# A change to a kernel

A Trainium2 kernel in raw Bass. Each change is traced through the code before it is run; then its result is given, and at the end why.

## The inputs

From the reference program:

~~~python
D_MODEL = 1024
BATCH = 1
SEQ = 1024
DEPTH = 1
MEM_LEN = 256
EPS = 1e-6
ROPE_BASE = 10000.0
RET_HEADS = 8
RET_QK_WIDTH = D_MODEL // 2
RET_V_WIDTH = D_MODEL
RET_DK = RET_QK_WIDTH // RET_HEADS
RET_DV = RET_V_WIDTH // RET_HEADS
CHUNK = 128
S5_WIDTH = D_MODEL
S5_GROUP = 16
S5_GROUPS = S5_WIDTH // S5_GROUP
S5_STATE = 64
D_MIX = RET_V_WIDTH + S5_WIDTH
IN_COLS = 2 * RET_QK_WIDTH + 2 * RET_V_WIDTH + 2 * S5_WIDTH
SPLITS = (RET_QK_WIDTH, 2 * RET_QK_WIDTH, 2 * RET_QK_WIDTH + RET_V_WIDTH,
          2 * RET_QK_WIDTH + 2 * RET_V_WIDTH, 2 * RET_QK_WIDTH + 2 * RET_V_WIDTH + S5_WIDTH)
XA_HEADS = 4
XA_DH = D_MODEL // XA_HEADS
MIX_WIDTH = D_MODEL
N_MIXERS = 4
GROUP_WIDTH = MIX_WIDTH // N_MIXERS
HEADS_PER_GROUP = 4
HEAD_DIM = GROUP_WIDTH // HEADS_PER_GROUP
SGU_CHUNK = 128
SC_WIDTH = 3
DN_CONV_WIDTH = 4
DN_CHUNK = 64
GLA_CHUNK = 64
GLA_GATE_RANK = 16
GLA_GATE_TEMP = 16.0
D_FF = ((8 * D_MODEL // 3 + 255) // 256) * 256
_G = GROUP_WIDTH
def setup_inputs(seed=0):
    out = dict(first_inputs(seed))
    for name, value in second_inputs(seed + 1).items():
        if name != "x":
            out[name + "_2"] = value
    return out
def setup_inputs(seed=0):
    import zlib
    import numpy as np
    out = dict(_drawn_inputs(seed))
    spreads = {}
    factors = {'ret_gn_g': 3.233,
     's5_a_re': 8.0,
     's5_b_re': 3.42,
     's5_b_im': 3.397,
     's5_c_re': 3.347,
     's5_c_im': 3.45,
     's5_glu_w': 2.692,
     's5_glu_b': 8.0,
     'norm2_g': 8.0,
     'norm_mem_g': 8.0}
    for name, (base, spread) in spreads.items():
        noise = np.random.default_rng([zlib.crc32(name.encode()), seed]).standard_normal(out[name].shape)
        drawn = base * np.exp(spread * noise) if base else spread * noise
        out[name] = __import__('jax').numpy.asarray(drawn.astype(out[name].dtype))
    for name, factor in factors.items():
        out[name] = (out[name] * factor).astype(out[name].dtype)
    return out
~~~

## The kernel

This version passes the check below. Parts that the changes do not touch are left out, as marked.

~~~python
import math
from contextlib import ExitStack
import numpy as np
import concourse.bass as bass
from concourse import mybir
F32 = mybir.dt.float32
F32R = mybir.dt.float32r
I32 = mybir.dt.int32
ALU = mybir.AluOpType
ACT = mybir.ActivationFunctionType
AX = mybir.AxisListType
P = 128
D = 1024
L = 1024
TT = L // P
KT = D // P
MEM = 256
EPS = 1e-6
HALF = 512
RH, RDK, RDV = 8, 64, 128
SG, SP_, SN = 64, 16, 64
SC = 8
NCH = L // SC
# ... lines 24 to 38 left out
for later, earlier, total in (e.split() for e in (
        "gt s5b_t 16, pre s5b_mm 16, cum s5y_t 8, tr s5y_mm 8, a s5y_tt 8, kv s5_bt_t 16, q_t sg_mm 8, av sg_t 8,"
        "turn s5_r 1, gtc s5b_ut 16, ex s5y_ut 8, ln s5y_yo 8, ee s5_bt 16, trc s5_cp 8, q sg_gl 8, zs sg_root 8,"
        "root sg_hi 9, hi s5_act 4, zero s5_prm 1, ab s5b_s 16, la s5b_ur 16, kg s5y_ur 8, at s5y_ys 16, s s5_xpw 16,"
# ... lines 43 to 89 left out
def build(nc, I, out):
# ... lines 91 to 100 left out
    toep_d = scratch("toep_d", (P, SC, SG * SP_))
# ... lines 102 to 133 left out
        def by(self, n):
            self.count += n
            return self.hw, n
# ... lines 137 to 151 left out
    X = at("X", "x", 0, [P, TT, D])
    OP_HI = at("OP_HI", "ophi", 0, [P, KT, L], F32R)
    OP_LO = at("OP_LO", "oplo", 0, [P, KT, L], F32R)
    W_HI = at("W_HI", "whi", 0, [P, 2, KT, HALF], F32R)
    W_LO = at("W_LO", "wlo", 0, [P, 2, KT, HALF], F32R)
    RAW = at("RAW", "raw", 0, [P, 2, 4, HALF])
# ... lines 158 to 160 left out
    st = at("st", "small", 0, [P, 64])
# ... lines 162 to 185 left out
    gemms, blocks, halves = {}, [], []
    raw_total = [0, 0]
    count = [0]
    def add_gemm(name, weight, col_blocks, major, tiles, row0=0, engine="act"):
        g = Gemm()
        g.name, g.major, g.tiles, g.engine = name, major, tiles, engine
# ... lines 192 to 194 left out
        for segs in col_blocks:
            b = len(blocks)
            width = sum(n for _, n in segs)
            if major == "tok":
                units = [(b, t, 0, width) for t in range(tiles)]
            else:
                step = min(HALF, tiles)
                units = [(b, c, h, step) for c in range(width // P) for h in range(tiles // step)]
            g.units += units
            count[0] += len(units)
            blocks.append((width, count[0]))
            for half in range(2):
                r = len(halves)
                raw_total[r % 2] += 16 * len(segs)
                halves.append((weight, row0 + half * HALF, segs, b, half, raw_total[r % 2], width))
        g.end = count[0]
        gemms[name] = g
    def cols(a, b):
        return [[(c, min(HALF, b - c))] for c in range(a, b, HALF)]
    w_in, w_out = I["w_in"][0], I["w_out"][0]
    add_gemm("xk", I["xa_wk"][0], cols(0, D), "ch", MEM)
    add_gemm("xv", I["xa_wv"][0], cols(0, D), "tok", MEM // P)
    add_gemm("u", w_in, cols(3072, 4096), "tok", TT)
    add_gemm("qk", w_in, cols(0, 1024), "tok", TT)
    add_gemm("v", w_in, cols(1024, 2048), "tok", TT)
    add_gemm("gret", w_in, cols(2048, 3072), "ch", L)
    add_gemm("gs5", w_in, cols(4096, 5120), "ch", L)
    add_gemm("glu", I["s5_glu_w"][0], cols(0, D), "ch", L)
    add_gemm("out_ret", w_out, cols(0, D), "tok", TT, row0=0, engine="dve")
    add_gemm("out_s5", w_out, cols(0, D), "tok", TT, row0=D, engine="dve")
    add_gemm("xq", I["xa_wq"][0], cols(0, D), "ch", L)
    add_gemm("xo", I["xa_wo"][0], cols(0, D), "tok", TT, engine="dve")
    w_in2 = I["w_in_2"][0]
    add_gemm("ptok", w_in2, [[(0, 512)], [(2048, 264), (3080, 16)], [(2312, 512)], [(2824, 256), (3096, 256)]],
             "tok", TT)
    add_gemm("pch", w_in2, cols(512, 2048), "ch", L)
    add_gemm("out2", I["w_out_2"][0], cols(0, D), "tok", TT, engine="dve")
    raw_in = [sem("raw_in0"), sem("raw_in1")]
    w_split = sem("w_split")
    w_hi = sem("w_hi")
    mm_done = sem("mm_done")
    bank_act = sem("bank_act")
    bank_dve = sem("bank_dve")
    ost_out = [sem(f"ost_out{i}") for i in range(4)]
    act_total, dve_total = [0], [0]
    for g in gemms.values():
        g.free0_act, g.free0_dve = act_total[0], dve_total[0]
        (act_total if g.engine == "act" else dve_total)[0] += len(g.units)
        g.free1_act, g.free1_dve = act_total[0], dve_total[0]
    issued = [0]
    def sp_weights(sp, upto):
        alone(sp_weights_steps(sp, upto, 0))
    def sp_weights_steps(sp, upto, block0):
        while issued[0] < min(upto, len(halves)):
            r = issued[0]
            yield 8 * (halves[r][3] - block0 - 2) + 0.05
            weight, row, segs, _, _, _, _ = halves[r]
            if r >= 2:
                sp.wait_ge(*w_split(r - 1))
            c = 0
            for c0, n in segs:
                sp.dma_start(RAW[:, r % 2, :, c:c + n],
                             weight[row:row + HALF, c0:c0 + n].rearrange("(k p) n -> p k n", p=P))\
                  .then_inc(*raw_in[r % 2].by(16))
                c += n
# ... lines 260 to 265 stand in the diff
            if b >= 2 and half == 0:
                pool.wait_ge(*mm_done(blocks[b - 2][1]))
            if b == gemms["out2"].first_block + 1 and half == 0:
                pool.wait_ge(*fin_g.lo(TT))
# ... lines 270 to 275 stand in the diff
    def pe_gemm(pe, name, ready=()):
        alone(pe_gemm_steps(pe, name, ready))
    def pe_gemm_steps(pe, name, ready=()):
        g = gemms[name]
        for s, v in ready:
            pe.wait_ge(*s(v))
        if g.engine == "act" and g.free0_dve:
            pe.wait_ge(*bank_dve(g.free0_dve))
        if g.engine == "dve" and g.free0_act:
            pe.wait_ge(*bank_act(g.free0_act))
        mine, base = (bank_act, g.free0_act) if g.engine == "act" else (bank_dve, g.free0_dve)
        last = -1
        for n, (b, a, h, width) in enumerate(g.units):
            yield n
            if b != last:
                pe.wait_ge(*w_split(2 * b + 2))
                last = b
            if base + n - 3 > 0:
                pe.wait_ge(*mine(base + n - 3))
            bank = (g.first + n) % 4
            slot = b % 2
            for i, (act_part, w_part) in enumerate(((OP_HI, W_HI), (OP_HI, W_LO), (OP_LO, W_HI))):
                for k in range(KT):
                    start, stop = i == 0 and k == 0, i == 2 and k == KT - 1
                    if g.major == "tok":
                        ins = nc.tensor.matmul(PS[:, bank, 0:width], act_part[:, k, a * P:(a + 1) * P],
                                               w_part[:, slot, k, 0:width], start=start, stop=stop)
                    else:
                        ins = nc.tensor.matmul(PS[:, bank, 0:width], w_part[:, slot, k, a * P:(a + 1) * P],
                                               act_part[:, k, h * HALF:h * HALF + width], start=start, stop=stop)
            ins.then_inc(*mm_done.by(1))
    stores = [0]
    def act_gemm_store(act, name, dst, func=ACT.Copy):
        alone(act_gemm_store_steps(act, name, dst, func))
    def act_gemm_store_steps(act, name, dst, func=ACT.Copy):
        g = gemms[name]
        for n, (b, a, h, width) in enumerate(g.units):
            yield n + 0.9
            s = stores[0]
            act.wait_ge(*mm_done(g.first + n + 1))
            if s >= 4:
                act.wait_ge(*ost_out[s % 4](16 * (s // 4)))
            act.activation(OST[:, s % 4, 0:width], PS[:, (g.first + n) % 4, 0:width], func)\
               .then_inc(*bank_act.by(1))
            act.wait_ge(*bank_act(g.free0_act + n + 1))
            places = dst(b - g.first_block, a, h, width)
            act.dma_start(places, OST[:, s % 4, 0:width]).then_inc(*ost_out[s % 4].by(16))
            stores[0] += 1
    store_ends, total = {}, 0
    for name in ("xk", "xv", "u", "qk", "v", "gret", "gs5", "xq", "ptok", "pch"):
        total += len(gemms[name].units)
        store_ends[name] = total
    def wait_stores(eng, name):
        n = store_ends[name]
        for i in range(4):
            if (n - i + 3) // 4 > 0:
                eng.wait_ge(*ost_out[i](16 * ((n - i + 3) // 4)))
    def dve_gemm_add(dve, name):
        g = gemms[name]
        for n, (b, a, h, width) in enumerate(g.units):
            c = (b - g.first_block) * HALF
            dve.wait_ge(*mm_done(g.first + n + 1))
            nc.vector.tensor_tensor(X[:, a, c:c + width], X[:, a, c:c + width],
                                    PS[:, (g.first + n) % 4, 0:width], ALU.add).then_inc(*bank_dve.by(1))
    sq_done, st_a, st_b = sem("sq_done"), sem("st_a"), sem("st_b")
    xn_full, xn_turned = sem("xn_full"), sem("xn_turned")
    op_hi_done, op_lo_done = sem("op_hi_done"), sem("op_lo_done")
    x_in, grow_in = sem("x_in"), sem("grow_in")
    norms = []
# ... lines 345 to 351 stand in the diff
        for t in range(tiles):
            if t == 0 or step:
                act.wait_ge(*ready[0](ready[1] + t * step))
# ... lines 355 to 362 stand in the diff
            .then_inc(*st_a.by(1))
        dve.wait_ge(*st_b(q + 1))
        return nc.vector.reciprocal(st[:, 24:24 + tiles], st[:, 16:16 + tiles])
    def dve_norm_split(dve, q, chain, tiles=TT):
        base = turned_base(q)
        chain(dve_norm_rstd(dve, q, tiles))
        dve.wait_ge(*grow_in(16 * (q + 1)))
        def lo(t):
            dve.wait_ge(*op_hi_done(base + t + 1))
            p = turn_bank(base + t)
            nc.vector.tensor_tensor(OP_LO[:, :, t * P:(t + 1) * P], PS_T(p),
                                    OP_HI[:, :, t * P:(t + 1) * P].bitcast(F32), ALU.subtract)\
                .then_inc(*op_lo_done.by(1))
        for t in range(tiles):
            if t >= 2:
                dve.wait_ge(*xn_turned(base + t - 1))
            nc.vector.scalar_tensor_tensor(XN[:, t % 2, :], X[:, t, :], st[:, 24 + t:25 + t], GROW[:, :],
                                           ALU.mult, ALU.mult).then_inc(*xn_full.by(1))
            if t:
                lo(t - 1)
        lo(tiles - 1)
    def turn_bank(n):
        return 4 + 2 * (n % 2)
    def PS_T(p):
        return PS[:, p:p + 2, :].rearrange("p b (c t) -> p (b c) t", t=P)
    def pe_norm(pe, q, tiles=TT):
        base = turned_base(q)
        if q == 0:
            pe.wait_ge(*consts_in(16))
        for t in range(tiles):
            pe.wait_ge(*xn_full(base + t + 1))
            if base + t >= 2:
                pe.wait_ge(*op_lo_done(base + t - 1))
            for c in range(KT):
                ins = nc.tensor.transpose(PS_T(turn_bank(base + t))[:, c, :], XN[:, t % 2, c * P:(c + 1) * P],
                                          ident)
            ins.then_inc(*xn_turned.by(1))
    def act_norm_hi(act, q, free=(), tiles=TT):
        base = turned_base(q)
        for s, v in free:
            act.wait_ge(*s(v))
        for t in range(tiles):
            act.wait_ge(*xn_turned(base + t + 1))
            act.activation(OP_HI[:, :, t * P:(t + 1) * P], PS_T(turn_bank(base + t)), ACT.Copy)\
               .then_inc(*op_hi_done.by(1))
    norms += [MEM // P, TT, TT, TT, TT, TT, TT]
    turned = [0, 1, 2, 4, 5]
    turned_by = {}
    def turned_base(q):
        return sum(norms[j] for j in turned if j < q)
    for q_ in range(7):
# ... lines 414 to 416 left out
    def sp_gain(sp, q, ready=()):
        for s, v in ready:
            sp.wait_ge(*s(v))
        row = I[gains[q]]
        row = row[0:1, :] if len(row.shape) == 2 else row.rearrange("(a n) -> a n", a=1)
        sp.dma_start(GROW[:, :], row.to_broadcast([P, D])).then_inc(*grow_in.by(16))
    PW = at("PW", "stage", 0, [32, 24, P])
    PRM = at("PRM", "stage", 12288, [P, 8, PAIRS])
    DD = at("DD", "stage", 13312, [SP_, SG, SP_])
    PLACE = at("PLACE", "stage", 17408, [SP_, P + SP_])
    DCOL = at("DCOL", "stage", 18432, [SP_, SG])
    A8T = at("A8T", "small", 1024, [P, 2, 2, PAIRS])
    BNAT = at("BNAT", "x", 0, [P, 2, PAIRS, SP_])
    T12 = at("T12", "x", 4096, [P, 2, 2, PAIRS, SP_])
    T34 = at("T34", "x", 12288, [P, 2, 2, PAIRS, SP_])
    CNAT = at("CNAT", "x", 20480, [P, 8, 2, SN])
    CP = at("CP", "x", 24576, [P, 2, PAIRS, SP_])
    RSB = at("RSB", "x", 28672, [P, SG * SP_])
    XPW = at("XPW", "ophi", 0, [P, 2, PAIRS, SC, SP_])
    CPW = at("CPW", "oplo", 0, [P, 2, PAIRS, SC, SP_])
    BT = at("BT", "whi", 0, [P, PAIRS, 2, P])
    ZER = at("ZER", "wlo", 0, [P, SG * SP_])
    CPB = at("CPB", "wlo", 4096, [P, 2, PAIRS, 2, SP_])
    s5_in = sem("s5_in")
    s5_small = sem("s5_small")
    s5_act = sem("s5_act")
    s5_prm_t = sem("s5_prm_t")
    s5_prm = sem("s5_prm")
    s5_cp_t = sem("s5_cp_t")
    s5_cp = sem("s5_cp")
    s5_xpw = sem("s5_xpw")
    s5_cpw = sem("s5_cpw")
    s5_dd = sem("s5_dd")
    s5_r = sem("s5_r")
    s5_rsb = sem("s5_rsb")
    s5_bt_t = sem("s5_bt_t")
    s5_bt = sem("s5_bt")
    s5_zero_out, s5_bt_out = sem("s5_zero_out"), sem("s5_bt_out")
    s5_out = sem("s5_out")
    PRE_LOADS = 12
    def sp_s5_tables(sp):
        loads = [
            (PW[:, 0, :], I["s5_a_re"][0].rearrange("(q b) s -> q (b s)", b=2)),
            (PW[:, 1, :], I["s5_a_im"][0].rearrange("(q b) s -> q (b s)", b=2)),
            (PW[:, 2, 0:2], I["s5_log_dt"].rearrange("a (q b) -> (a q) b", b=2)),
            (BNAT[0:P, 0, :, :], I["s5_b_re"][0].rearrange("(q b) s c -> (b s) q c", b=2)),
            (BNAT[0:P, 1, :, :], I["s5_b_im"][0].rearrange("(q b) s c -> (b s) q c", b=2)),
            (CNAT[:, :, 0, :], I["s5_c_re"][0].rearrange("(t g) c s -> (g c) t s", g=8)),
            (CNAT[:, :, 1, :], I["s5_c_im"][0].rearrange("(t g) c s -> (g c) t s", g=8)),
            (DCOL[:, :], I["s5_d"].rearrange("a (g c) -> (a c) g", c=SP_)),
            (PLACE[:, :], I["c_place"]),
        ]
        for dst, src in loads:
            sp.dma_start(dst, src).then_inc(*s5_in.by(16))
        sp_weights(sp, 2)
        sp.wait_ge(*s5_rsb(1))
        for i in range(SC - 1):
# ... lines 474 to 484 stand in the diff
    S5_STORES = 16 * (SC + 2)
    S5_LOADED = 16 * 9
    def reduce_angle(chain, angle, r, n):
        V = nc.vector
        chain(V.tensor_scalar(n, angle, 1.0 / TWO_PI, ROUND, ALU.mult, ALU.add))
        chain(V.tensor_scalar(n, n, ROUND, None, ALU.subtract))
        chain(V.scalar_tensor_tensor(r, n, -PI_A, angle, ALU.mult, ALU.add))
        chain(V.scalar_tensor_tensor(r, n, -PI_B, r, ALU.mult, ALU.add))
        chain(V.scalar_tensor_tensor(r, n, -PI_C, r, ALU.mult, ALU.add))
        chain(V.tensor_scalar(r, r, PI_SAFE, -PI_SAFE, ALU.min, ALU.max))
    def dve_s5_tables(dve, chain):
        V = nc.vector
        w = lambda k: PW[:, k, :]
        MUL, ADD, SUB = ALU.mult, ALU.add, ALU.subtract
        def tt(o, a, b, op):
            chain(V.tensor_tensor(o, a, b, op))
        V.memset(halfpi[:, :], math.pi / 2).then_inc(*s5_small.by(1))
        V.memset(ZER[:, :], 0.0).then_inc(*s5_rsb.by(1))
        V.memset(CPB[:, :, :, :, :], 0.0).then_inc(*s5_rsb.by(1))
        dve.wait_ge(*s5_in(S5_LOADED))
        dve.wait_ge(*s5_act(1))
        chain(V.tensor_copy(w(4).rearrange("q (b s) -> q b s", b=2), PW[:, 3, 0:2].unsqueeze(2).to_broadcast([32, 2, SN])))
        tt(w(5), w(0), w(4), MUL)
        tt(w(6), w(1), w(4), MUL)
        reduce_angle(chain, w(6), w(7), w(8))
        chain(V.scalar_tensor_tensor(w(9), w(7), -1.0, w(7), MUL, ALU.max))
        V.tensor_copy(w(10), w(9)).then_inc(*s5_small.by(1))
        dve.wait_ge(*s5_act(4))
        tt(w(14), w(11), w(13), MUL)
        tt(w(15), w(11), w(12), MUL)
        tt(w(3), w(0), w(0), MUL)
        tt(w(4), w(1), w(1), MUL)
        tt(w(3), w(3), w(4), ADD)
        chain(V.reciprocal(w(5), w(3)))
        chain(V.tensor_scalar(w(6), w(14), -1.0, None, ADD))
        tt(w(7), w(6), w(0), MUL)
        tt(w(8), w(15), w(1), MUL)
        tt(w(7), w(7), w(8), ADD)
        tt(w(16), w(7), w(5), MUL)
        tt(w(7), w(15), w(0), MUL)
        tt(w(8), w(6), w(1), MUL)
        tt(w(7), w(7), w(8), SUB)
        tt(w(17), w(7), w(5), MUL)
        re, im = 14, 15
        for k in range(3):
            tt(w(7), w(re), w(re), MUL)
            tt(w(8), w(im), w(im), MUL)
            tt(w(9), w(re), w(im), MUL)
            re, im = (18, 19) if k % 2 == 0 else (20, 21)
            tt(w(re), w(7), w(8), SUB)
            chain(V.tensor_scalar(w(im), w(9), 2.0, None, MUL))
# ... lines 536 to 552 left out
        for e in range(SC):
            j = SC - 1 - e
            chain(V.tensor_tensor(T12[:, 0], src, spread(fac[0]), MUL))
            chain(V.tensor_tensor(T12[:, 1], src, spread(fac[1]), MUL))
            V.tensor_tensor(XPW[:, 0, :, j, :], T12[:, 0, 0], T12[:, 1, 1], SUB).then_inc(*s5_xpw.by(1))
            V.tensor_tensor(XPW[:, 1, :, j, :], T12[:, 0, 1], T12[:, 1, 0], ADD).then_inc(*s5_xpw.by(1))
            dve.wait_ge(*s5_xpw(2 * e + 2))
            src, fac = XPW[:, :, :, j, :], (0, 1)
        dve.wait_ge(*s5_r(1))
        for half in range(2):
            V.tensor_copy(RSB[:, half * HALF:(half + 1) * HALF], PS[:, 4 + half, :]).then_inc(*s5_rsb.by(1))
    def pool_s5_tables(pool, chain):
# ... lines 565 to 571 left out
        for i in range(SC):
            G.tensor_tensor(T34[:, 0], src, spread(0), ALU.mult).then_inc(*s5_cpw.by(1))
            G.tensor_tensor(T34[:, 1], src, spread(6), ALU.mult).then_inc(*s5_cpw.by(1))
            pool.wait_ge(*s5_cpw(4 * i + 2))
            G.tensor_tensor(CPW[:, 0, :, i, :], T34[:, 0, 0], T34[:, 1, 1], ALU.subtract).then_inc(*s5_cpw.by(1))
            G.tensor_tensor(CPW[:, 1, :, i, :], T34[:, 0, 1], T34[:, 1, 0], ALU.add).then_inc(*s5_cpw.by(1))
            pool.wait_ge(*s5_cpw(4 * i + 4))
# ... lines 579 to 598 left out
    def pe_s5_tables(pe):
# ... lines 600 to 611 left out
        pe.wait_ge(*s5_xpw(2 * SC))
# ... lines 613 to 622 left out
        for half in range(2):
            T.matmul(PS[:, 4 + half, :], PLACE[:, 0:P],
                     DD[:, 32 * half:32 * half + 32, :].rearrange("p g c -> p (g c)"), start=True, stop=False)
# ... lines 626 to 631 left out
        ins.then_inc(*s5_r.by(1))
    SCAN = at("SCAN", "x", 0, [P, 2, PAIRS, NCH + 1])
    U8 = at("U8", "stage", 8192, [P, SC, P])
# ... lines 635 to 646 left out
    def sp_s5_in(sp):
# ... lines 648 to 650 left out
        for m in range(PARTS):
            if m % 2 == 0:
# ... lines 653 to 656 left out
                sp.dma_start(U8[:, :, :], u_d.rearrange("(n j) c -> n j c", j=SC)[:, :, q * P:(q + 1) * P])\
# ... lines 658 to 696 left out
    def dve_s5_in(dve):
        nc.vector.memset(SCAN[:, :, :, 0:1], 0.0).then_inc(*scan_step.by(1))
        def regroup(m):
# ... lines 700 to 702 left out
            half = U8[:, :, 64 * (m % 2):64 * (m % 2) + 64]
            nc.vector.tensor_copy(URq[:, :, :].rearrange("n g (j c) -> n g j c", j=SC),
                                  half.rearrange("n j (g c) -> n g j c", g=4)).then_inc(*s5b_ur.by(1))
# ... lines 706 to 731 left out
    UY = at("UY", "ophi", 0, [P, 2, SC, P])
    TY = at("TY", "ophi", 8192, [P, 2, SC, P])
    CY = at("CY", "ophi", 16384, [P, 2, 4, 2, P])
    UTy = at("UTy", "ophi", 24576, [P, 8, P])
    YS = at("YS", "ophi", 28672, [P, SC, 8, SP_])
    YO = at("YO", "oplo", 0, [P, KT, NCH, SC])
# ... lines 738 to 742 left out
    def sp_s5_y(sp):
        sp.wait_ge(*s5_zero_out(16 * (SC - 1)))
        sp.wait_ge(*mm_done(gemms["gs5"].end))
        for q in range(8):
# ... lines 747 to 750 left out
            sp.dma_start(UY[:, b], u_d.rearrange("(n j) c -> n j c", j=SC)[:, :, q * P:(q + 1) * P]).then_inc(*s.by(16))
            sp.dma_start(TY[:, b], toep_d[:, :, q * P:(q + 1) * P]).then_inc(*s.by(16))
            sp.dma_start(CY[:, b], cc_d[:, 4 * q:4 * q + 4, :, :]).then_inc(*s.by(16))
    def pe_s5_y(pe):
# ... lines 755 to 757 left out
        def turn_back(q):
# ... lines 759 to 761 left out
            for i in range(SC):
# ... lines 763 to 804 left out
    def dve_split_y(dve):
        for k in range(KT):
            dve.wait_ge(*la_hi(k + 1))
            nc.vector.tensor_tensor(OP_LO[:, k, :], YO[:, k].rearrange("c n i -> c (n i)"),
                                    OP_HI[:, k, :].bitcast(F32), ALU.subtract).then_inc(*la_lo.by(1))
    def dve_s5_y(dve):
        def regroup(q):
# ... lines 812 to 814 left out
            nc.vector.tensor_copy(URy[:, :, :].rearrange("n g (j c) -> n g j c", j=SC),
                                  UY[:, q % 2].rearrange("n j (g c) -> n g j c", g=8)).then_inc(*s5y_ur.by(1))
        regroup(0)
        for q in range(8):
# ... lines 819 to 823 left out
            for par in range(2):
                nc.vector.tensor_copy(YS[:, :, par::2, :].rearrange("n i g c -> n g i c"),
                                      PS[:, 4 + par, :].rearrange("n (g i c) -> n g i c", g=4, i=SC))\
# ... lines 827 to 854 left out
    def dve_load_operand(dve):
        for k in range(KT):
            dve.wait_ge(*la_hi(KT + k + 1))
            nc.vector.tensor_tensor(OP_LO[:, k, :], LA[:, k % 4, :], OP_HI[:, k, :].bitcast(F32), ALU.subtract)\
# ... lines 859 to 894 left out
    def dve_glu(dve):
        g = gemms["glu"]
        for n, (b, a, h, _) in enumerate(g.units):
            c = 4 * (b - g.first_block) + a
            s = slice(h * HALF, (h + 1) * HALF)
# ... lines 900 to 940 left out
    def sp_retention(sp):
# ... lines 942 to 945 left out
        rows = lambda t: slice(t * P, (t + 1) * P)
# ... lines 947 to 1020 left out
    def act_retention(act):
# ... lines 1022 to 1031 left out
        for t in range(TT):
# ... lines 1033 to 1036 left out
            act.activation(RRS[:, 1, :], RRS[:, 0, :], ACT.Sqrt).then_inc(*r_root.by(1))
            act.wait_ge(*r_g(2 * t + 2))
            act.activation(OP_HI[:, :, t * P:(t + 1) * P], GOR[:, :, :], ACT.Copy).then_inc(*r_hi.by(1))
    def dve_retention(dve, chain):
        V = nc.vector
        MUL, ADD, SUB = ALU.mult, ALU.add, ALU.subtract
# ... lines 1043 to 1196 left out
    def dve_attention_scores(dve, chain):
        V = nc.vector
        for t in range(TT):
# ... lines 1200 to 1202 left out
            chain(V.tensor_reduce(st_[:, 0, :], PS[:, 2 * (t % 2):2 * (t % 2) + 2, :]
                                  .rearrange("p b (h m) -> p (b h) m", h=2), AX.X, ALU.max))
# ... lines 1205 to 1210 left out
    def dve_attention_outputs(dve):
        for t in range(TT):
            yield t + 2.25
            dve.wait_ge(*xa_hi(t + 1))
            nc.vector.tensor_tensor(OP_LO[:, :, t * P:(t + 1) * P], PS_T(6),
                                    OP_HI[:, :, t * P:(t + 1) * P].bitcast(F32), ALU.subtract)\
# ... lines 1217 to 1219 left out
    def dve_norm_inplace(dve, q, chain):
        chain(dve_norm_rstd(dve, q))
        dve.wait_ge(*grow_in(16 * (q + 1)))
        for t in range(TT):
            nc.vector.scalar_tensor_tensor(X[:, t, :], X[:, t, :], st[:, 24 + t:25 + t], GROW[:, :],
                                           ALU.mult, ALU.mult).then_inc(*inplace.by(1))
    def rows_of(ap):
        return ap.rearrange("(t p) d -> p t d", p=P)
# ... lines 1228 to 1258 left out
    def dve_conv(dve, chain):
# ... lines 1260 to 1277 left out
        for n in range(2):
# ... lines 1279 to 1288 left out
            V.tensor_tensor(OP_LO[:, OPC_CONV + n, :], acc, OP_HI[:, OPC_CONV + n, :].bitcast(F32), ALU.subtract)\
# ... lines 1290 to 1377 left out
    def act_sgu(act):
        for t in range(TT):
# ... lines 1380 to 1386 left out
            act.activation(SBN[:, 9:10], SBN[:, 8:9], ACT.Sqrt).then_inc(*sg_root.by(1))
# ... lines 1388 to 1395 left out
    def dve_sgu(dve, chain):
        V = nc.vector
        MUL, ADD, SUB = ALU.mult, ALU.add, ALU.subtract
# ... lines 1399 to 1429 left out
    class Finish:
        def __init__(self, tag, region, off, op_tile, weight):
# ... lines 1432 to 1440 left out
            self.ms, self.root = sem(f"{tag}_ms"), sem(f"{tag}_root")
# ... lines 1442 to 1450 left out
        def dve_norm(self, dve, chain, t, bank, later):
# ... lines 1452 to 1459 left out
            chain(V.tensor_reduce(self.ST[:, 0, :], self.SQ[:, :, :], AX.X, ALU.add))
            V.tensor_scalar(self.ST[:, 1, :], self.ST[:, 0, :], 1.0 / GD, EPS, ALU.mult, ALU.add).then_inc(*self.ms.by(1))
            yield later
            dve.wait_ge(*self.root(t + 1))
# ... lines 1464 to 1468 left out
        def act_root(self, act, t):
            act.wait_ge(*self.ms(t + 1))
            act.activation(self.ST[:, 2, :], self.ST[:, 1, :], ACT.Sqrt).then_inc(*self.root.by(1))
# ... lines 1472 to 1491 left out
        def dve_lo(self, dve, t):
            dve.wait_ge(*self.hi(t + 1))
            k = self.op_tile
            nc.vector.tensor_tensor(OP_LO[:, k:k + 2, t * P:(t + 1) * P], self.OG[:, :, :],
                                    OP_HI[:, k:k + 2, t * P:(t + 1) * P].bitcast(F32), ALU.subtract)\
# ... lines 1497 to 1524 left out
    dn = {n: sem(f"dn_{n}") for n in (
        "in0", "in1", "par", "sp", "e1", "g", "ag", "gm", "ex", "dec", "dt", "ss", "rt", "kk", "tr", "trc", "la",
        "lt", "ct", "c1", "p1", "p1c", "w", "v", "uw", "u", "ws", "vn", "ks", "s", "zero")}
    def sp_delta(sp):
# ... lines 1529 to 1535 left out
        for t in range(TT):
            yield max(0, t - 0.95)
            rows, s = slice(t * P, (t + 1) * P), dn[f"in{t % 2}"]
# ... lines 1539 to 1613 left out
    def pe_delta_tail(pe):
        T = nc.tensor
        for t in range(TT):
            KK, TR, AT, WT = KK2[t % 2], TR2[t % 2], AT2[t % 2], WT2[t % 2]
            for c in range(2):
# ... lines 1619 to 1623 left out
                r = slice(64 * c, 64 * c + 64)
# ... lines 1625 to 1640 left out
                ins.then_inc(*dn["ks"].by(1))
# ... lines 1642 to 1648 left out
    def act_delta_prepare(act):
# ... lines 1650 to 1659 left out
        for t in range(TT):
            yield max(0, t - 0.42)
            act.wait_ge(*dn["ss"](t + 1))
            act.activation(DRS[:, 1, :], DRS[:, 0, :], ACT.Sqrt).then_inc(*dn["rt"].by(1))
# ... lines 1664 to 1693 left out
    def dve_delta_prepare(dve, chain):
        V = nc.vector
        MUL, ADD, SUB = ALU.mult, ALU.add, ALU.subtract
        yield 0
        dve.wait_ge(*dn["par"](48))
        dve.wait_ge(*w_split(2 * gemms["out2"].first_block + 2))
        V.memset(SD[:, :, :], 0.0).then_inc(*dn["zero"].by(1))
        chain(V.tensor_tensor(GTB[:, 0], CAB[:, :, 0:4], ADT[:, 1, :].unsqueeze(1).to_broadcast([P, TT, GH]), ADD))
        V.scalar_tensor_tensor(GTB[:, 1], GTB[:, 0], -1.0, GTB[:, 0], MUL, ALU.max).then_inc(*dn["sp"].by(1))
# ... lines 1703 to 1713 left out
        for t in range(TT):
# ... lines 1715 to 1726 left out
            chain(V.tensor_reduce(DRS[:, 2, :], sq, AX.X, ADD))
# ... lines 1728 to 1743 left out
    def dve_delta_head(dve, chain):
        V = nc.vector
        MUL, SUB = ALU.mult, ALU.subtract
# ... lines 1747 to 1750 left out
            chain(V.tensor_tensor(DTB[:, :, :], DTU[:, :, :], K["before"].unsqueeze(1).to_broadcast([P, 4, P]), MUL))
# ... lines 1752 to 1784 left out
    def dve_delta_tail(dve, chain):
        V = nc.vector
        MUL, ADD, SUB = ALU.mult, ALU.add, ALU.subtract
        for t in range(TT):
            DU = DU2[t % 2]
            for c in range(2):
                r = slice(64 * c, 64 * c + 64)
# ... lines 1792 to 1799 left out
                dve.wait_ge(*dn["ks"](n + 1))
# ... lines 1801 to 1803 left out
                for a in range(2):
                    h = slice(64 * a, 64 * a + 64)
# ... lines 1806 to 1842 left out
    def pe_gla(pe):
# ... lines 1844 to 1848 left out
        for t in range(TT):
# ... lines 1850 to 1884 left out
            for c in range(2):
                r = slice(64 * c, 64 * c + 64)
# ... lines 1887 to 1890 left out
            for c in range(2):
                yield s + 0.45 + 0.05 * c
                r = slice(64 * c, 64 * c + 64)
# ... lines 1894 to 1940 left out
    def dve_gla(dve, chain):
        V = nc.vector
        MUL, ADD, SUB = ALU.mult, ALU.add, ALU.subtract
# ... lines 1944 to 1949 left out
        for t in range(TT):
# ... lines 1951 to 1974 left out
            for c in range(2):
# ... lines 1976 to 1984 left out
                for a in range(2):
                    h = slice(64 * a, 64 * a + 64)
# ... lines 1987 to 1998 left out
    WD_HI, WD_LO = flat2(W_HI[:, 1, 0:4, :]), flat2(W_LO[:, 1, 0:4, :])
    A_HI, A_LO = flat2(W_HI[:, 1, 4:8, :]), flat2(W_LO[:, 1, 4:8, :])
# ... lines 2001 to 2005 left out
    def sp_ffn(sp):
        sp.wait_ge(*w_split(len(halves)))
        def load(i, first):
            for half in range(2):
                if not first:
                    sp.wait_ge(*ff_split(3 * i + half - 2))
                for m in range(2):
                    src = wgu[half * HALF:(half + 1) * HALF, bass.ds(i * 256 + m * FF, 256)]
                    sp.dma_start(RAW[:, half, :, m * 256:(m + 1) * 256], src.rearrange("(k p) n -> p k n", p=P))\
                      .then_inc(*ff_raw[half].by(16))
# ... lines 2016 to 2022 left out
    def pool_ffn(pool):
        G = nc.gpsimd
        pool.wait_ge(*mm_done(gemms["out2"].end))
        for i in range(FFB):
            def split(part, raw, hi, lo):
                G.tensor_scalar(hi, raw, 1.0, 1.0, ALU.mult, ALU.mult).then_inc(*ff_whi.by(1))
                pool.wait_ge(*ff_whi(3 * i + part + 1))
                G.tensor_tensor(lo, raw, hi.bitcast(F32), ALU.subtract).then_inc(*ff_split.by(1))
            if i:
                pool.wait_ge(*ff_gu(4 * i))
            for half in range(2):
                pool.wait_ge(*ff_raw[half](32 * i + 32))
                ks = slice(4 * half, 4 * half + 4)
                split(half, RAW[:, half], W_HI[:, 0, ks, :], W_LO[:, 0, ks, :])
# ... lines 2037 to 2040 left out
    def pe_ffn(pe):
# ... lines 2042 to 2044 left out
        def turn(i, first=False):
            pe.wait_ge(*ff_split(3 * i + 2))
            for u in range(4):
# ... lines 2048 to 2050 left out
                for m in range(2):
                    bank = 2 * (u % 2) + m
                    for n, (w, x) in enumerate(((W_HI, OP_HI), (W_LO, OP_HI), (W_HI, OP_LO))):
                        for k in range(KT):
                            ins = T.matmul(PS[:, bank, :], w[:, 0, k, m * 256 + f * P:m * 256 + (f + 1) * P],
                                           x[:, k, th * HALF:(th + 1) * HALF],
                                           start=n == 0 and k == 0, stop=n == 2 and k == KT - 1)
                ins.then_inc(*ff_gu.by(1))
            pe.wait_ge(*ff_split(3 * i + 3))
            for v in range(16):
                t, c = v // 2, v % 2
                if v == 0:
                    pe.wait_ge(*ff_alo(4 * i + 2))
                if v == 8:
                    pe.wait_ge(*ff_alo(4 * i + 4))
                if not (first and v < 4):
                    pe.wait_ge(*ff_x(16 * i + v - 3))
                for n, (a, w) in enumerate(((A_HI, WD_HI), (A_HI, WD_LO), (A_LO, WD_HI))):
                    for f in range(2):
                        ins = T.matmul(PS[:, 4 + v % 4, :], a[:, f, t * P:(t + 1) * P],
                                       w[:, f, c * HALF:(c + 1) * HALF], start=n == 0 and f == 0,
                                       stop=n == 2 and f == 1)
                ins.then_inc(*ff_dn.by(1))
        turn(0, first=True)
        with pe.Fori(1, FFB) as i:
            turn(i)
    def act_ffn(act):
        def turn(i, first=False):
            for u in range(4):
                th, f = u // 2, u % 2
                act.wait_ge(*ff_gu(4 * i + u + 1))
                act.activation(GSB[:, u % 2, :], PS[:, 2 * (u % 2), :], ACT.Silu).then_inc(*ff_silu.by(1))
                act.wait_ge(*ff_ab(4 * i + u + 1))
                if u == 0 and not first:
                    act.wait_ge(*ff_dn(16 * i))
                act.activation(A_HI[:, f, th * HALF:(th + 1) * HALF], AB[:, u % 2, :], ACT.Copy).then_inc(*ff_ahi.by(1))
        turn(0, first=True)
        with act.Fori(1, FFB) as i:
            turn(i)
    def dve_ffn(dve):
        V = nc.vector
        with dve.Fori(0, FFB) as i:
            for u in range(4):
                th, f = u // 2, u % 2
                dve.wait_ge(*ff_silu(4 * i + u + 1))
                V.tensor_tensor(AB[:, u % 2, :], PS[:, 2 * (u % 2) + 1, :], GSB[:, u % 2, :], ALU.mult)\
                    .then_inc(*ff_ab.by(1))
                dve.wait_ge(*ff_ahi(4 * i + u + 1))
                V.tensor_tensor(A_LO[:, f, th * HALF:(th + 1) * HALF], AB[:, u % 2, :],
                                A_HI[:, f, th * HALF:(th + 1) * HALF].bitcast(F32), ALU.subtract).then_inc(*ff_alo.by(1))
            for v in range(16):
                t, c = v // 2, v % 2
                dve.wait_ge(*ff_dn(16 * i + v + 1))
                V.tensor_tensor(X[:, t, c * HALF:(c + 1) * HALF], X[:, t, c * HALF:(c + 1) * HALF],
                                PS[:, 4 + v % 4, :], ALU.add).then_inc(*ff_x.by(1))
    done = lambda name: (mm_done, gemms[name].end)
# ... lines 2107 to 2120 stand in the diff
            sp.dma_start(X[:, :, :], x_view).then_inc(*x_in.by(16))
            sp_weights(sp, weights_before("qk"))
            together(sp_weights_steps(sp, 2 * gemms["v"].first_block + 4, gemms["qk"].first_block), sp_s5_in(sp))
            sp_weights(sp, weights_before("glu"))
            sp_s5_y(sp)
            wait_stores(sp, "gs5")
            retention = sp_retention(sp)
            first_part(retention)
            together(sp_weights_steps(sp, 2 * gemms["out_ret"].first_block + 4, gemms["glu"].first_block), sp_glu(sp))
            for s in glu_out:
                sp.wait_ge(*s(16 * 8))
            alone(retention)
            sp.wait_ge(*r_lo(TT))
            sp.dma_start(X[:, :, :], x_view).then_inc(*x_in.by(16))
            sp_weights(sp, weights_before("out_s5"))
            sp_load_operand(sp, st_d)
            sp_gain(sp, 2)
            sp_weights(sp, weights_before("xq"))
            sp.wait_ge(*bank_dve(gemms["out_s5"].free1_dve))
            sp.wait_ge(*xn_full(turned_base(2) + TT))
            sp.dma_start(rows_of(x1_d), X[:, :, :]).then_inc(*x_out.by(16))
            sp_gain(sp, 3)
            sp_weights(sp, weights_before("xo"))
            sp.wait_ge(*x_out(16))
            wait_stores(sp, "xq")
            sp_attention(sp)
            sp.wait_ge(*xa_lo(TT))
            sp.dma_start(X[:, :, :], rows_of(x1_d)).then_inc(*x_in.by(16))
            sp_weights(sp, weights_before("ptok"))
            sp.wait_ge(*inplace(TT))
            sp_gain(sp, 4)
            sp.dma_start(rows_of(x2_d), X[:, :, :]).then_inc(*x_out.by(16))
            sp_weights(sp, 2 * gemms["pch"].first_block + 4)
            together(sp_weights_steps(sp, 2 * gemms["out2"].first_block + 2, gemms["pch"].first_block), sp_sgu(sp))
            together(sp_conv(sp), sp_delta(sp), sp_gla(sp))
            sp.wait_ge(*fin_d.lo(TT))
            sp_weights(sp, len(halves))
            sp.dma_start(X[:, :, :], rows_of(x2_d)).then_inc(*x_in.by(16))
            sp_gain(sp, 5)
            sp_ffn(sp)
            sp.wait_ge(*xn_full(turned_base(5) + TT))
            sp_gain(sp, 6)
            sp.wait_ge(*inplace(2 * TT))
            sp.dma_start(out[0].rearrange("(t p) d -> p t d", p=P), X[:, :, :]).then_inc(*x_out.by(16))
            sp.wait_ge(*x_out(48))
        @block.gpsimd
        def _(pool):
            pool_s5_tables(pool, None)
            pool.wait_ge(*s5_zero_out(16 * (SC - 1)))
            pool.wait_ge(*s5_bt_out(16))
            pool.wait_ge(*s5_r(1))
            pool_split_all(pool)
            pool_ffn(pool)
# ... lines 2174 to 2184 stand in the diff
            act_gemm_store(act, "v", tok_to(v_d))
            act_gemm_store(act, "gret", ch_to(gret_d), func=ACT.Silu)
            act_gemm_store(act, "gs5", ch_to(gs5_d), func=ACT.Silu)
            act_s5_y(act)
            act_split_y(act)
            retention = act_retention(act)
            first_part(retention)
            act_glu(act)
            alone(retention)
            act.wait_ge(*mm_done(gemms["out_ret"].end))
            act_load_operand(act)
            act_norm_stats(act, 2, ready=last_column_block("out_s5"), step=1)
            act_norm_hi(act, 2, free=[done("out_s5")])
            act_gemm_store(act, "xq", ch_to(qa_d))
            together(act_attention_scores(act), act_attention_outputs(act))
            act_norm_stats(act, 3, ready=last_column_block("xo"), step=1)
            act_norm_stats(act, 4, ready=(inplace, 1), step=1)
            act_norm_hi(act, 4, free=[done("xo")])
            act_gemm_store(act, "ptok", lambda b, a, h, w: ptok_d[a * P:(a + 1) * P, PTOK0[b]:PTOK0[b] + w])
            together(act_gemm_store_steps(act, "pch", ch_to(pch_d)), act_sgu(act))
            together(act_conv(act), act_delta_prepare(act), act_delta_head(act), act_delta_tail(act), act_gla(act))
            act_norm_stats(act, 5, ready=last_column_block("out2"), step=1)
            act_norm_hi(act, 5, free=[done("out2")])
            act_ffn(act)
            act_norm_stats(act, 6, ready=(ff_x, 16 * (FFB - 1) + 2), step=2)
        @block.vector
        def _(dve):
# ... lines 2212 to 2217 stand in the diff
            dve_s5_y(dve)
            dve_split_y(dve)
            retention = dve_retention(dve, chain)
            first_part(retention)
            dve_glu(dve)
            alone(retention)
            dve.wait_ge(*x_in(48))
            dve_gemm_add(dve, "out_ret")
            dve_load_operand(dve)
            dve_gemm_add(dve, "out_s5")
            dve_norm_split(dve, 2, chain)
            together(dve_attention_scores(dve, chain), dve_attention_outputs(dve))
            dve.wait_ge(*x_in(64))
            dve_gemm_add(dve, "xo")
            dve_norm_inplace(dve, 3, chain)
            dve_norm_split(dve, 4, chain)
            dve.wait_ge(*x_out(32))
            dve.wait_ge(*pc_in(PC_LOADED))
            alone(dve_sgu(dve, chain))
            together(dve_conv(dve, chain), dve_delta_prepare(dve, chain), dve_delta_head(dve, chain), dve_delta_tail(dve, chain), dve_gla(dve, chain))
            dve.wait_ge(*x_in(80))
            dve_gemm_add(dve, "out2")
            dve_norm_split(dve, 5, chain)
            dve_ffn(dve)
            dve_norm_inplace(dve, 6, chain)
        @block.tensor
        def _(pe):
            pe_s5_tables(pe)
            pe_norm(pe, 0, tiles=2)
            pe_gemm(pe, "xk", ready=[(op_lo_done, 2)])
            pe_gemm(pe, "xv")
            pe_norm(pe, 1)
            pe_gemm(pe, "u", ready=[(op_lo_done, turned_base(1) + TT)])
            together(pe_gemm_steps(pe, "qk"), pe_s5_in(pe))
            pe_gemm(pe, "v")
            pe_gemm(pe, "gret")
            pe_gemm(pe, "gs5")
            pe_s5_y(pe)
            pe_gemm(pe, "glu", ready=[(la_lo, KT)])
            pe_retention(pe)
            pe_gemm(pe, "out_ret", ready=[(r_lo, TT)])
            pe_gemm(pe, "out_s5", ready=[(la_lo, 2 * KT)])
            pe_norm(pe, 2)
            pe_gemm(pe, "xq", ready=[(op_lo_done, turned_base(2) + TT)])
            together(pe_attention_scores(pe), pe_attention_outputs(pe))
            pe_gemm(pe, "xo", ready=[(xa_lo, TT)])
            pe_norm(pe, 4)
            pe_gemm(pe, "ptok", ready=[(op_lo_done, turned_base(4) + TT)])
            together(pe_gemm_steps(pe, "pch"), pe_sgu(pe))
            pe.wait_ge(*bank_act(gemms["pch"].free1_act))
            together(pe_conv(pe), pe_delta_head(pe), pe_delta_tail(pe), pe_gla(pe))
            pe_gemm(pe, "out2", ready=[(fin_d.lo, TT), (fin_g.lo, TT)])
            pe_norm(pe, 5)
            pe_ffn(pe)
    for before, total in SHARED.values():
        assert sems[before].count == total, (before, sems[before].count, total)
INPUTS = [
    "x", "mem", "positions", "norm1_g", "w_in", "ret_gn_g", "s5_a_re", "s5_a_im", "s5_log_dt", "s5_b_re",
# ... lines 2276 to 2288 left out
    I = {n: nc.dram_tensor(f"in_{n}", a.shape, mybir.dt.from_np(a.dtype), kind="ExternalInput").ap()
         for n, a in arrays.items()}
# ... lines 2291 to 2294 left out
~~~

## The check

Each version is built for the chip and then run in the instruction-level simulator with its race detector on. The run must end, and the outputs must be finite and agree with the reference within bounds. A version can fail by a data race, a semaphore race, a deadlock, NaN or inf, wrong values, a read of memory that it has not written, or a refusal by the build. The simulator fills memory that was never written with NaN and refuses most reads of bytes that still belong to an earlier tile. The race detector takes semaphore waits and drains, with what follows from them, as order. Queue order serves between TensorE's matmuls and transposes, except in the row-tile case below; on another engine it does not order a compute instruction's write after an earlier compute instruction's read, whatever the distance. It also counts as data races, when nothing orders them, two engines on one PSUM bank and 32-partition quadrant, reads included; two matmuls from different row tiles of one tiling mode into one bank and quadrant; and two Pool instructions in which different Q7 cores both read or both write the same 16 partitions, the cores being counted from each operand's start partition. A wait on an engine's compute instruction covers its earlier compute instructions. Most reads of SBUF or PSUM bytes last written under another tensor's name are refused, padding included.

## Change 1, to the kernel above

~~~diff
--- before.py
+++ after.py
@@ -260,6 +260,15 @@
             issued[0] += 1
     def weights_before(name):
         return 2 * gemms[name].first_block + 6
+    FIRST_HALVES = 8
+    def dve_split_first(dve):
+        for r in range(FIRST_HALVES):
+            b, half, width = halves[r][3], halves[r][4], halves[r][6]
+            ks = slice(4 * half, 4 * half + 4)
+            dve.wait_ge(*w_hi(r + 1))
+            nc.vector.tensor_tensor(W_LO[:, b % 2, ks, 0:width], RAW[:, r % 2, :, 0:width],
+                                    W_HI[:, b % 2, ks, 0:width].bitcast(F32), ALU.subtract)\
+                .then_inc(*w_split.by(1))
     def pool_split_all(pool):
         for r, (_, _, _, b, half, arrived, width) in enumerate(halves):
             pool.wait_ge(*raw_in[r % 2](arrived))
@@ -270,6 +279,10 @@
             raw = RAW[:, r % 2, :, 0:width]
             hi = W_HI[:, b % 2, 4 * half:4 * half + 4, 0:width]
             nc.gpsimd.tensor_scalar(hi, raw, 1.0, 1.0, ALU.mult, ALU.mult).then_inc(*w_hi.by(1))
+            if r < FIRST_HALVES:
+                continue
+            if r == FIRST_HALVES:
+                pool.wait_ge(*w_split(FIRST_HALVES))
             pool.wait_ge(*w_hi(r + 1))
             nc.gpsimd.tensor_tensor(W_LO[:, b % 2, 4 * half:4 * half + 4, 0:width], raw, hi.bitcast(F32),
                                     ALU.subtract).then_inc(*w_split.by(1))
@@ -345,7 +358,10 @@
     JUNK = XN[:, :, :]
     def norm_base(q):
         return sum(norms[:q])
-    def act_norm_stats(act, q, ready, step=0, tiles=TT):
+    def act_norm_root(act, q, tiles=TT):
+        act.wait_ge(*st_a(q + 1))
+        act.activation(st[:, 16:16 + tiles], st[:, 8:8 + tiles], ACT.Sqrt).then_inc(*st_b.by(1))
+    def act_norm_stats(act, q, ready, step=0, tiles=TT, root=True):
         base = norm_base(q)
         if base:
             act.wait_ge(*xn_turned(turned_base(q)))
@@ -355,8 +371,8 @@
             ins = act.activation(XN[:, t % 2, :], X[:, t, :], ACT.Square, accum_out=st[:, t:t + 1])
             ins.then_inc(*sq_done.by(1))
             act.wait_ge(*sq_done(base + t + 1))
-        act.wait_ge(*st_a(q + 1))
-        act.activation(st[:, 16:16 + tiles], st[:, 8:8 + tiles], ACT.Sqrt).then_inc(*st_b.by(1))
+        if root:
+            act_norm_root(act, q, tiles)
     def dve_norm_rstd(dve, q, tiles=TT):
         dve.wait_ge(*sq_done(norm_base(q) + tiles))
         nc.vector.tensor_scalar(st[:, 8:8 + tiles], st[:, 0:tiles], 1.0 / D, EPS, ALU.mult, ALU.add)\
@@ -474,11 +490,14 @@
             sp.dma_start(toep_d[SP_ * (i + 1):P, i, :], ZER[SP_ * (i + 1):P, :]).then_inc(*s5_zero_out.by(16))
         sp.wait_ge(*s5_bt(16))
         sp.dma_start(bct_d, BT[:, :, :, :]).then_inc(*s5_bt_out.by(16))
+        sp.wait_ge(*s5_xpw(2 * SC))
+        sp.dma_start(X[:, 0:2, :], rows_of(I["mem"][0])).then_inc(*x_in.by(16))
         sp.wait_ge(*s5_cpw(4 * SC))
         for c in range(2):
             sp.dma_start(cc_d[:, :, c, :], CPW[:, c, :, :, :].rearrange("p q i c -> p q (i c)"))\
               .then_inc(*s5_out.by(16))
         sp.wait_ge(*s5_rsb(4))
+        sp_gain(sp, 0)
         for i in range(SC):
             rows = SP_ * (i + 1)
             sp.dma_start(toep_d[0:rows, i, :], RSB[P - rows:P, :]).then_inc(*s5_out.by(16))
@@ -2107,14 +2126,12 @@
     tok_to = lambda dram_: (lambda b, a, h, w: dram_[a * P:(a + 1) * P, b * HALF:b * HALF + w])
     ch_to = lambda dram_: (lambda b, a, h, w: dram_[(4 * b + a) * P:(4 * b + a + 1) * P, h * HALF:h * HALF + w])
     last_column_block = lambda name: (bank_dve, gemms[name].free1_dve - TT + 1)
-    x_view, mem_view = rows_of(I["x"][0]), rows_of(I["mem"][0])
+    x_view = rows_of(I["x"][0])
     with nc.Block() as block:
         @block.sync
         def _(sp):
             sp.dma_start(CONST[:, :], I["c_base"]).then_inc(*consts_in.by(16))
             sp_s5_tables(sp)
-            sp_gain(sp, 0)
-            sp.dma_start(X[:, 0:2, :], mem_view).then_inc(*x_in.by(16))
             sp_weights(sp, weights_before("xk"))
             sp_columns(sp)
             sp_gain(sp, 1, ready=[(xn_full, 2), (s5_out, S5_STORES)])
@@ -2174,11 +2191,14 @@
         @block.scalar
         def _(act):
             act_s5_tables(act)
+            act.wait_ge(*s5_cpw(4 * SC))
+            act.wait_ge(*s5_r(1))
             act_norm_stats(act, 0, ready=(x_in, 16), tiles=2)
             act_norm_hi(act, 0, free=[(s5_out, S5_STORES)], tiles=2)
-            act_norm_stats(act, 1, ready=(x_in, 32))
+            act_norm_stats(act, 1, ready=(x_in, 32), root=False)
             act_gemm_store(act, "xk", lambda b, a, h, w: ka_d[(4 * b + a) * P:(4 * b + a + 1) * P, :])
             act_gemm_store(act, "xv", tok_to(va_d))
+            act_norm_root(act, 1)
             act_norm_hi(act, 1, free=[done("xv")])
             act_gemm_store(act, "u", tok_to(u_d))
             together(act_gemm_store_steps(act, "qk", tok_to(qk_d)), act_s5_in(act))
@@ -2212,6 +2232,7 @@
             chain = Chain(dve, sem("dve_chain"))
             dve_s5_tables(dve, chain)
             dve_norm_split(dve, 0, chain, tiles=2)
+            dve_split_first(dve)
             dve_norm_split(dve, 1, chain)
             dve_s5_in(dve)
             dve_s5_scan(dve)
~~~

### Trace

1. The hunks, in order.
 - (a) `dve_split_first` is new: DVE writes `W_LO` and increments `w_split` for halves 0 to 7.
 - (b) `pool_split_all` skips its low part for r < 8 and waits `w_split(8)` at r = 8.
 - (c) `act_norm_root` is split out of `act_norm_stats`, with a `root` flag; it touches `st`, `st_a`, `st_b`.
 - (d) `sp_s5_tables` loads mem into `X[:, 0:2, :]` after `s5_xpw(16)`, and issues `sp_gain(sp, 0)` before the `toep_d` stores.
 - (e) The old gain and mem load go, and `mem_view` with them.
 - (f) ACT gains waits on `s5_cpw(32)` and `s5_r(1)`; norm 1's root moves behind the `xv` stores.
 - (g) DVE calls `dve_split_first` between norms 0 and 1.

2. Which blocks are halves 0 to 7? `xk` has two blocks of 512 in "ch" form with tiles = 256, so 4 units each and `blocks[0][1]` = 4, `blocks[1][1]` = 8. `xv` has two "tok" blocks of 2 units, ending at 12. Each block has two halves, so r = 0..7 are blocks 0..3, all 512 wide. The slice `ks = slice(4 * half, 4 * half + 4)` equals Pool's `4 * half:4 * half + 4`, and the RAW slot is `r % 2` in both. The values match the old low part.

3. Is the DVE instruction legal? RAW is F32, `hi` is bitcast to F32, and the output is F32R in SBUF, the same form as the `OP_LO` subtraction. Both SBUF inputs start at partition 0, so the different-quadrant hang that the Trainium skill gives in "VectorE: DVE Perf Modes" has no case here.

4. Does DVE read RAW and `W_HI` after they are written? It waits `w_hi(r + 1)`. Pool increments that on its high copy, which followed `raw_in[r % 2](arrived)`. Both reads are ordered by that chain.

5. Can RAW be overwritten too early? For r = 2, SP waits `w_split(1)`, now DVE's increment for r = 0. DVE's read ends there, and Pool's read of that slot ended at `w_hi(1)`, which DVE had awaited. At r = 7 SP waits `w_split(6)`, DVE's r = 5. Every reuse is covered.

6. Can `W_LO` or `W_HI` be overwritten while in use? At r = 4 Pool waits `mm_done(4)`, so PE has finished block 0. DVE's write of `W_LO` slot 0 follows `w_hi(5)` and inherits this. Pool's new `W_HI` slot 0 must also follow DVE's reads for r = 0, 1: PE waited `w_split(2)` before block 0, and `mm_done(4)` follows PE. At r = 6 the same holds with `mm_done(8)` and `w_split(4)`.

 The older tenants of "wlo" are `ZER` and `CPB`. Pool waits `s5_zero_out(112)` and `s5_r(1)` before any high copy, and DVE follows `w_hi(1)`. `BT` in "whi" is released by `s5_bt_out(16)`.

7. Does `w_split` now have two incrementers that can meet one wait? DVE makes 1..8. Pool's first is 9, after `pool.wait_ge(*w_split(FIRST_HALVES))`. A wait at 8 or less can be met by DVE alone. The total is unchanged. Pool's consecutive high copies all start at partition 0, so each Q7 core keeps its own 16 partitions.

8. Does the new DVE order deadlock? After norm 0, DVE does r = 0..3 as Pool provides `w_hi(1..4)`; RAW refills wait only `w_split(1..4)`. For r = 4 Pool needs `mm_done(4)`: PE units 0..3 need `op_lo_done` 2 (norm 0, finished) and `w_split(2)`, and no bank wait, since `base + n - 3` is at most 0. For r = 6 `mm_done(8)` is needed: PE unit 4 waits `bank_act(1)`, from ACT's `xk` store.

 ACT reaches that store after `act_norm_stats(act, 1, ..., root=False)`, which waits `xn_turned(2)` and `x_in(32)`. SP issues the x load after six halves (the last wait is `w_split(4)`), `sp_columns` (body left out, place unchanged), `xn_full(2)` and `s5_out`. None of these needs ACT past norm 0. With the old root in place ACT would wait `st_a(2)`, which DVE now issues only after half 7; `root=False` breaks that cycle.

9. Does the tail close? DVE's r = 6, 7 need raw loads that SP issues after the x load, waiting `w_split(5)` and `w_split(6)`. PE then does `xv` with `w_split(6)` and `w_split(8)`, and ACT stores its 4 units. ACT next waits `st_a(2)`; DVE, past half 7, gives it once `sq_done(10)` holds, which ACT signalled earlier. `st_b(2)` returns, PE is at `pe_norm(pe, 1)`, and `act_norm_hi` waits `done("xv")` = 12. No cycle remains.

10. Does the earlier mem load hit live bytes? `X[:, 0:2, :]` is bytes 0..8192 of "x": `BNAT` at 0..4096 and `T12[:, 0]` at 4096..8192. `T34` begins at 12288 and `RSB` at 28672, outside. The printed last use of `T12` is in the e loop, whose last increment is `s5_xpw` 16; SP waits exactly 2 * SC = 16. A wait on DVE's instruction covers its earlier reads of `BNAT`. Lines 536 to 552 lie before that loop, so they are covered too. Other engines' left-out lines may name `BNAT`, but nothing printed shows it.

11. What did ACT lose when x_in(16) came earlier? It used to imply `s5_cpw(32)` and `s5_rsb(4)`. Norm 0's squares write XN, whose place is left out. If it lies in "stage", it meets `PW`, `PRM`, `DD`. Pool's users end with `s5_cpw(32)`. PE's `PLACE` and `DD` reads end with `s5_r(1)`, and PE had waited `s5_xpw(16)`, which covers DVE's reads there. ACT's own `PW` reads come before `s5_act(4)`, which DVE awaited, so they are ordered through the same chain rather than by queue order.

 What `s5_rsb(4)` added was DVE's reads of PSUM banks 4 and 5. PE rewrites those in `pe_norm` after `xn_full(1)`, a later DVE instruction.

12. Do ACT's table evacuations clash with later PSUM writes? SP still waits `s5_bt(16)` before the mem load, and Pool's `s5_bt_out` precedes every split that PE's gemm awaits. Closed.

13. Is `sp_gain(sp, 0)` early enough to harm? It stands after `s5_cpw(32)` and `s5_rsb(4)`. Formerly only `toep_d` stores lay between, with no wait, so GROW's write has the same predecessors. `grow_in(16)` and `x_in(16)` stay the first counts. `s5_out` still totals 160, and `act_norm_hi` waits all of it before writing `OP_HI` over `XPW`. The `CPW` bytes under `OP_LO` follow through `op_hi_done`.

14. Does the delayed root clash in `st`? Norm 1 squares write `st[:, 0:8]` after `xn_turned(2)`, which follows DVE's last read of norm 0. DVE writes `st[:, 8:16]` after `sq_done(10)`, past ACT's first root. DVE writes XN only after `st_b(2)`, past the junk squares. `OP_HI` is rewritten only after `xv`.

15. Names: `rows_of` and `x_in` exist when `sp_s5_tables` is called, and no printed line still uses `mem_view`.

16. Weighing: no fault was found on the printed lines. The riskiest new access is the mem load over `BNAT` and `T12`, closed by `sp.wait_ge(*s5_xpw(2 * SC))`; next is ACT's earlier write of XN, closed by the waits on `s5_cpw(4 * SC)` and `s5_r(1)`. The remaining doubt is the unseen placement of XN and GROW. The version is expected to pass.

Verdict before the run: it passes the check (chance of passing: 87 in 100).

### Result

The version passed the check.

## Why change 1 passed

A near version deadlocked:

~~~text
DeadlockException: Deadlock detected!
simulate(): machine quiescent with 48 timeline(s) still parked — deadlock:
  core 0 I-1316: parked on SemWait { wait: SyncWait { sync_type: semaphore, id: 112, ant_name: Some("st_a"), wait_mode: sem_ge_imm, wait_value: Some(2), wait_reg: None }, receive_overhead_ns: 8 }
  core 0 I-260: parked on SemWait { wait: SyncWait { sync_type: semaphore, id: 102, ant_name: Some("w_split"), wait_mode: sem_ge_imm, wait_value: Some(7), wait_reg: None }, receive_overhead_ns: 0 }
[cut]
~~~

From that version to this one:

~~~diff
--- before.py
+++ after.py
@@ -359,5 +359,8 @@
     def norm_base(q):
         return sum(norms[:q])
-    def act_norm_stats(act, q, ready, step=0, tiles=TT):
+    def act_norm_root(act, q, tiles=TT):
+        act.wait_ge(*st_a(q + 1))
+        act.activation(st[:, 16:16 + tiles], st[:, 8:8 + tiles], ACT.Sqrt).then_inc(*st_b.by(1))
+    def act_norm_stats(act, q, ready, step=0, tiles=TT, root=True):
         base = norm_base(q)
         if base:
@@ -369,6 +372,6 @@
             ins.then_inc(*sq_done.by(1))
             act.wait_ge(*sq_done(base + t + 1))
-        act.wait_ge(*st_a(q + 1))
-        act.activation(st[:, 16:16 + tiles], st[:, 8:8 + tiles], ACT.Sqrt).then_inc(*st_b.by(1))
+        if root:
+            act_norm_root(act, q, tiles)
     def dve_norm_rstd(dve, q, tiles=TT):
         dve.wait_ge(*sq_done(norm_base(q) + tiles))
@@ -2193,7 +2196,8 @@
             act_norm_stats(act, 0, ready=(x_in, 16), tiles=2)
             act_norm_hi(act, 0, free=[(s5_out, S5_STORES)], tiles=2)
-            act_norm_stats(act, 1, ready=(x_in, 32))
+            act_norm_stats(act, 1, ready=(x_in, 32), root=False)
             act_gemm_store(act, "xk", lambda b, a, h, w: ka_d[(4 * b + a) * P:(4 * b + a + 1) * P, :])
             act_gemm_store(act, "xv", tok_to(va_d))
+            act_norm_root(act, 1)
             act_norm_hi(act, 1, free=[done("xv")])
             act_gemm_store(act, "u", tok_to(u_d))
~~~

The version could most easily have broken in the loop between ACT and DVE. DVE now runs `dve_split_first` before `dve_norm_split(dve, 1, chain)`, so `st_a(2)` comes only after half r = 7. Half 6 needs Pool's `w_hi(7)`, and Pool first waits `mm_done(8)`. PE's fifth `xk` unit waits `bank_act(1)`, which comes from ACT's `xk` store.

`act_norm_stats(act, 1, ready=(x_in, 32), root=False)` lets ACT reach that store without `st_a(2)`. `act_norm_root(act, 1)` follows the `xv` stores, by which time all eight halves are split.

The near version waited `st_a(q + 1)` with q = 1 inside `act_norm_stats`, before the `xk` stores. Its message fits: I-1316 is parked on `st_a` at 2, likely ACT. I-260 is parked on `w_split` at 7, likely SP before r = 8, since it waits `w_split(r - 1)`. SP had passed `w_split(6)` for r = 7, so halves 0 to 5 were split and half 6 was not. DVE's wait at `w_hi(7)`, Pool's at `mm_done(8)` and PE's at `bank_act(1)` follow from the code; the cut message does not show them.

The rule comes from the code: each engine takes its waits in program order, so a wait placed ahead of the work that it depends on closes a cycle.

The trace in hindsight. The forecast was right. Step 8 decided it: it follows `mm_done(8)` to `bank_act(1)`, and says that with the old root ACT would wait `st_a(2)`, "which DVE now issues only after half 7". The near run shows that deadlock. Step 9 carries the order through `xv` and the late root.

Steps 10, 11 and 13 leaned on left-out lines: other users of `BNAT`, and the places of XN and GROW. The result settles those doubts for the simulator only; the chip was not run.

To carry over. When work is moved to another engine ahead of a step that a third engine waits for, follow the moved work's last trip back through its buffer and bank waits, and check that none needs that third engine beyond its wait.
